# A change to a kernel

A Trainium2 kernel in Tile for eight cores. Each change is traced through the code before it is run; then its result is given, and at the end why.

## The inputs

From the reference program:

~~~python
D_MODEL = 2048
BATCH = 1
SEQ = 512
DEPTH = 1
MIX_WIDTH = D_MODEL
ATTN_WIDTH = MIX_WIDTH // 2
DELTA_WIDTH = MIX_WIDTH - ATTN_WIDTH
ATTN_HEAD_DIM = 64
N_ATTN_HEADS = ATTN_WIDTH // ATTN_HEAD_DIM
N_KV_HEADS = N_ATTN_HEADS // 4
GQA_GROUP = N_ATTN_HEADS // N_KV_HEADS
WINDOW = 128
ATTN_BLOCK = 128
NEG_INF = -1e30
N_BUCKETS = 32
MAX_DISTANCE = 128
DELTA_HEAD_DIM = 128
N_DELTA_HEADS = DELTA_WIDTH // DELTA_HEAD_DIM
CONV_WIDTH = 4
CHUNK = 64
D_FF = 4 * D_MODEL
DN_ALPHA = (2.0 * DEPTH) ** 0.25
DN_BETA = (8.0 * DEPTH) ** -0.25
LN_EPS = 1e-5
RMS_EPS = 1e-6
COL_ATTN_Q = N_ATTN_HEADS * ATTN_HEAD_DIM
COL_ATTN_KV = N_KV_HEADS * ATTN_HEAD_DIM
COL_DELTA_QKV = 3 * DELTA_WIDTH
COL_DELTA_SCALAR = N_DELTA_HEADS
COL_DELTA_Z = DELTA_WIDTH
N_IN_COLS = COL_ATTN_Q + 2 * COL_ATTN_KV + COL_DELTA_QKV + 2 * COL_DELTA_SCALAR + COL_DELTA_Z
kernel_name = "hymba_swa_sink_gdn_deepnorm"
_drawn_inputs = setup_float32
def setup_float32(seed: int = 0) -> dict:
    key = jax.random.key(0)
    ks = jax.random.split(key, 16)
    f32 = jnp.float32
    x = jax.random.normal(ks[0], (BATCH, SEQ, D_MODEL), f32)
    w_in = jax.random.normal(ks[1], (DEPTH, D_MODEL, N_IN_COLS), f32) * D_MODEL ** -0.5
    conv_w = jax.random.normal(ks[2], (DEPTH, CONV_WIDTH, 1, COL_DELTA_QKV), f32) * CONV_WIDTH ** -0.5
    a_log = jnp.log(jax.random.uniform(ks[3], (DEPTH, N_DELTA_HEADS), f32, 1.0, 16.0))
    dt = jnp.exp(jax.random.uniform(ks[4], (DEPTH, N_DELTA_HEADS), f32, math.log(1e-3), math.log(1e-1)))
    dt_bias = dt + jnp.log(-jnp.expm1(-dt))
    delta_norm_w = 1.0 + 0.02 * jax.random.normal(ks[5], (DEPTH, DELTA_HEAD_DIM), f32)
    attn_sinks = 0.5 * jax.random.normal(ks[6], (DEPTH, N_ATTN_HEADS), f32)
    rel_bias = 0.5 * jax.random.normal(ks[7], (N_BUCKETS, N_ATTN_HEADS), f32)
    w_o = jax.random.normal(ks[8], (DEPTH, MIX_WIDTH, D_MODEL), f32) * (MIX_WIDTH ** -0.5 * DN_BETA)
    ln1_g = 1.0 + 0.02 * jax.random.normal(ks[9], (DEPTH, D_MODEL), f32)
    ln1_b = 0.02 * jax.random.normal(ks[10], (DEPTH, D_MODEL), f32)
    w_up = jax.random.normal(ks[11], (DEPTH, D_MODEL, D_FF), f32) * D_MODEL ** -0.5
    w_down = jax.random.normal(ks[12], (DEPTH, D_FF, D_MODEL), f32) * (D_FF ** -0.5 * DN_BETA)
    ln2_g = 1.0 + 0.02 * jax.random.normal(ks[13], (DEPTH, D_MODEL), f32)
    ln2_b = 0.02 * jax.random.normal(ks[14], (DEPTH, D_MODEL), f32)
    return {"x": x, "w_in": w_in, "conv_w": conv_w, "a_log": a_log, "dt_bias": dt_bias,
            "delta_norm_w": delta_norm_w, "attn_sinks": attn_sinks, "rel_bias": rel_bias,
            "w_o": w_o, "ln1_g": ln1_g, "ln1_b": ln1_b, "w_up": w_up, "w_down": w_down,
            "ln2_g": ln2_g, "ln2_b": ln2_b}
def setup_float32(seed=0):
    import zlib
    import numpy as np
    out = dict(_drawn_inputs(seed))
    spreads = {}
    factors = {'delta_norm_w': 8.0,
     'attn_sinks': 32.018,
     'ln1_g': 2.673,
     'ln1_b': 2.728,
     'ln2_g': 7.702,
     'ln2_b': 7.738,
     'rel_bias': 4.371}
    for name, (base, spread) in spreads.items():
        noise = np.random.default_rng([zlib.crc32(name.encode()), seed]).standard_normal(out[name].shape)
        drawn = base * np.exp(spread * noise) if base else spread * noise
        out[name] = __import__('jax').numpy.asarray(drawn.astype(out[name].dtype))
    for name, factor in factors.items():
        out[name] = (out[name] * factor).astype(out[name].dtype)
    return out
def setup_inputs():
    return {k: jnp.asarray(v).astype(jnp.bfloat16) for k, v in setup_float32(0).items()}
~~~

## The kernel

This version passes the check below.

~~~python
import math
import ml_dtypes
import numpy as np
import concourse.bass as bass
from concourse import mybir
AF = mybir.ActivationFunctionType
ALU = mybir.AluOpType
AX = mybir.AxisListType
BF = mybir.dt.bfloat16
F32 = mybir.dt.float32
ALL = ("core_a", "core_b", "hbm")
GROUPS = [list(range(8))]
S = 512
D = 2048
KT = 16
T = 128
NP = S // T
NC = T // 128
SL_D = (0.15, 0.5, 0.8, 0.3)
SL_A = (1.0, 1.2, 1.5, 1.5)
SL_O = (0.0, 0.3, 1.0, 1.5)
ALPHA = 2.0 ** 0.25
LN_EPS = 1e-5
RMS_EPS = 1e-6
def input_shard_spec():
    return {
        "a_log": (None, ALL),
        "dt_bias": (None, ALL),
        "attn_sinks": (None, ALL),
        "rel_bias": (None, ALL),
        "w_o": (None, None, ALL),
        "ln1_g": (None, ALL),
        "ln1_b": (None, ALL),
        "w_up": (None, None, ALL),
        "w_down": (None, ALL, None),
    }
def _bucket(n):
    n = np.maximum(n, 0)
    nf = np.maximum(n, 1).astype(np.float32)
    large = 16 + (np.log(nf / np.float32(16)) / np.float32(math.log(8.0)) * np.float32(16)).astype(np.int32)
    return np.where(n < 16, n, np.minimum(large, 31))
def _consts():
    i = np.arange(128)
    row, col = i[:, None], i[None, :]
    ident = (row == col).astype(np.float32)
    anti = (row == 127 - col).astype(np.float32)
    mats = [ident, np.ones((128, 128), np.float32), np.full((128, 128), 1.0 / 128, np.float32)]
    for a, b in ((0, 1), (1, 3), (3, 5), (5, 7)):
        m = (row // (1 << b) == col // (1 << b)) & (row // (1 << a) < col // (1 << a))
        mats.append(-m.astype(np.float32))
    mats.append((row <= col).astype(np.float32))
    mats.append(anti)
    mats.append((np.arange(256)[None, :] == 112 + row % 16).astype(np.float32))
    hi = np.float32(ml_dtypes.bfloat16(ALPHA))
    mats += [ident * hi, ident * (np.float32(ALPHA) - hi)]
    cb = np.concatenate(mats, axis=1).astype(ml_dtypes.bfloat16)
    mask_t = np.where(row <= col, 0.0, -1e30).astype(np.float32)
    blk8 = (row % 16 == col % 16) / float(D)
    cf = np.concatenate([mask_t, blk8], axis=1).astype(np.float32)
    oh = np.zeros((33, 384), np.float32)
    for m in range(384):
        dist = 255 - m
        if 0 <= dist < 128:
            oh[int(_bucket(np.array([dist]))[0]), m] = 8.0
        else:
            oh[32, m] = -8e30
    sel = (i[None, :] // 16 == np.arange(8)[:, None]).astype(ml_dtypes.bfloat16)
    return cb, cf, oh.astype(ml_dtypes.bfloat16), sel
def kernel(tc, ins, outs):
    nc = tc.nc
    out = outs[0]
    x = ins["x"][0]
    w_in = ins["w_in"][0].rearrange("(k p) n -> p k n", p=128)
    cb_np, cf_np, oh_np, sel_np = _consts()
    sel_d = nc.inline_tensor(sel_np, "selc")
    cb_d, cf_d, oh_d = nc.inline_tensor(cb_np, "cbc"), nc.inline_tensor(cf_np, "cfc"), nc.inline_tensor(oh_np, "ohc")
    from contextlib import ExitStack, nullcontext
    with ExitStack() as es:
        cp = es.enter_context(tc.sbuf_pool(name="cp", bufs=1))
        wp = es.enter_context(tc.sbuf_pool(name="wp", bufs=2))
        ps = es.enter_context(tc.psum_pool(name="ps", bufs=1))
        ep = es.enter_context(tc.sbuf_pool(name="ep", bufs=1))
        dp = es.enter_context(tc.tile_pool(name="dp", bufs=1, space=bass.MemoryType.DRAM))
        def const(shape, dt, name):
            return cp.tile(shape, dt, name=name)
        single = {"un", "xf", "xg", "mr", "oa", "yg", "junk", "nu", "sp", "PP", "dts"}
        def work(shape, dt, name, bufs=None):
            return wp.tile(shape, dt, name=name, bufs=bufs or (1 if name in single else 2))
        def psum(kind, shape, name, dt=F32):
            return ps.tile(shape, dt, name=name, tag=kind, bufs={"mm": 3, "cv": 1, "dl": 2, "at": 1, "op": 1}[kind])
        last_in = {}
        def chain(ptile, first, last):
            key = id(ptile)
            if key in last_in:
                tc.add_manual_dep(
                    first.ins, last_in[key][1].ins.name,
                    mybir.DependencyInfo(mybir.DependencyClass.NoSync, mybir.DependencyReason.DATA),
                    reason="accumulation groups in one bank run one after another",
                )
            last_in[key] = (ptile, last)
        def group(ptile, out_ap, pairs):
            first = None
            n = len(pairs)
            for j, (l, r) in enumerate(pairs):
                m = nc.tensor.matmul(out_ap, lhsT=l, rhs=r, start=(j == 0), stop=(j == n - 1))
                first = first or m
            chain(ptile, first, m)
        def act(o, i, f, **kw):
            nc.scalar.activation(out=o, in_=i, func=f, **kw)
        def silu(o, e, c, src=None):
            act(e, c if src is None else src, AF.Exp, scale=-1.0)
            nc.vector.tensor_scalar(out=e, in0=e, scalar1=1e18, scalar2=None, op0=ALU.min)
            act(e, e, AF.Ln, bias=1.0)
            act(e, e, AF.Exp, scale=-1.0)
            nc.gpsimd.tensor_tensor(out=o, in0=c, in1=e, op=ALU.mult)
        cb = const([128, 13, 128], BF, "cb")
        cf = const([128, 2, 128], F32, "cf")
        ident, ones, ones128, trib, anti = (cb[:, j, :] for j in (0, 1, 2, 7, 8))
        mask_t, blk8 = (cf[:, j, :] for j in range(2))
        pick = cb[:, 9:11, :].rearrange("p a b -> p (a b)")
        xT012 = ep.tile([128, KT, 3 * T], BF, name="xT012")
        xT3 = ep.tile([128, KT, T], BF, name="xT3")
        xsh = const([128, 256], BF, "xsh")
        xl = const([128, 2, T], BF, "xl")
        def xT(p):
            return xT3 if p == 3 else xT012[:, :, p * T:(p + 1) * T]
        pid = nc.sync.partition_id()
        pid_a = nc.scalar.partition_id()
        pid_v = nc.vector.partition_id()
        pid_g = nc.gpsimd.partition_id()
        wup = [const([128, 4, 1024], BF, f"wup{q}") for q in range(4)]
        xtok = [wup[2 + b // 2][:, 2 * (b % 2):2 * (b % 2) + 2, :].rearrange("p a b -> p (a b)") for b in range(NP)]
        def load_x(b, parts=1):
            w = D // parts
            return [
                (xtok[b][:, j * w:(j + 1) * w], x[b * 128:(b + 1) * 128, j * w:(j + 1) * w]) for j in range(parts)
            ]
        paced_loads = []
        def paced(o, i):
            ld = nc.sync.dma_start(out=o, in_=i)
            if len(paced_loads) > 2:
                tc.add_manual_dep(
                    ld.ins, paced_loads[-3].ins.name,
                    mybir.DependencyInfo(mybir.DependencyClass.Sync, mybir.DependencyReason.DATA),
                    reason="at most three loads in flight",
                )
            paced_loads.append(ld)
        def load_w(name, off, width, p, ld):
            t = ep.tile([128, KT, 128], BF, name=name, tag=name, bufs=1)
            for k in range(0, KT, 8):
                ld(t[:, k:k + 8, :], w_in[:, k:k + 8, bass.ds(p * width + off, 128)])
            return t
        sy, sc_q, gp = nc.sync, nc.scalar, nc.gpsimd
        cbv = cb_d[:, :].rearrange("p (a b) -> p a b", b=128)
        cfv = cf_d[:, :].rearrange("p (a b) -> p a b", b=128)
        (x0a, x0b), = (load_x(0, 2),)
        sy.dma_start(out=cb[:, 0:1, :], in_=cbv[:, 0:1, :])
        sy.dma_start(out=x0a[0], in_=x0a[1])
        sy.dma_start(out=x0b[0], in_=x0b[1])
        for o, i in load_x(1):
            sy.dma_start(out=o, in_=i)
        sy.dma_start(out=xsh[:], in_=x[384:512, bass.ds(pid * 256, 256)])
        nc.scalar.preload_act_table_set("natural_log_exp_and_others")
        zero = const([128, 128], BF, "zero")
        nc.vector.memset(zero[:], 0.0)
        kvh = nc.sync.snap(pid // 2)
        rows = const([12, 128], BF, "rows")
        rows2 = const([5, 128], BF, "rows2")
        cwv = ins["conv_w"][0, :, 0, :].rearrange("t (s c) -> s t c", s=3)
        gp.dma_start(out=rows[:], in_=cwv[:, :, bass.ds(pid_g * 128, 128)])
        rb = const([33, 2], BF, "rb")
        nc.vector.memset(rb[32:33, :], 1.0)
        gp.dma_start(out=rb[0:32, :], in_=ins["rel_bias"][:, :])
        oh = const([33, 384], BF, "oh")
        gp.dma_start(out=oh[:], in_=oh_d[:, :])
        sc_b = const([128, 4], BF, "sc_b")
        wab = const([128, KT, 16], BF, "wab")
        wk = load_w("wk", 1536 + 1024, 128, pid, paced)
        sy.dma_start(out=sc_b[:, 0:1], in_=ins["a_log"][:, :].to_broadcast([128, 1]))
        sy.dma_start(out=sc_b[:, 1:2], in_=ins["dt_bias"][:, :].to_broadcast([128, 1]))
        sy.dma_start(out=sc_b[:, 2:4], in_=ins["attn_sinks"][:, :].to_broadcast([128, 2]))
        for o, i in load_x(2):
            sy.dma_start(out=o, in_=i)
        wq = load_w("wq", 1536, 128, pid, paced)
        sy.dma_start(out=wab[:], in_=w_in[:, :, 4608:4624])
        sy.dma_start(out=cf[:, 0:1, :], in_=cfv[:, 0:1, :])
        sy.dma_start(out=cb[:, 1:8, :], in_=cbv[:, 1:8, :])
        wv = load_w("wv", 1536 + 2048, 128, pid, paced)
        sy.dma_start(out=rows2[0:1, :], in_=ins["delta_norm_w"][:, :])
        sy.dma_start(out=rows2[1:3, :], in_=ins["ln1_g"][0].rearrange("(c p) -> c p", p=128))
        sy.dma_start(out=rows2[3:5, :], in_=ins["ln1_b"][0].rearrange("(c p) -> c p", p=128))
        wtok = ep.tile([128, KT, 130], BF, name="wtok")
        paced(o=wtok[:, :, 0:64], i=w_in[:, :, bass.ds(kvh * 64 + 1024, 64)])
        paced(o=wtok[:, :, 64:128], i=w_in[:, :, bass.ds(kvh * 64 + 1280, 64)])
        wqa = load_w("wqa", 0, 128, pid, paced)
        wz = load_w("wz", 4624, 128, pid, paced)
        sy.dma_start(out=cb[:, 8:13, :], in_=cbv[:, 8:13, :])
        sy.dma_start(out=cf[:, 1:2, :], in_=cfv[:, 1:2, :])
        wo = const([128, KT, 256], BF, "wo")
        l2s = const([8, 2, 256], BF, "l2s")
        sy.dma_start(out=l2s[:, 0, :], in_=ins["ln2_g"][0].rearrange("(d f) -> d f", d=8))
        sy.dma_start(out=l2s[:, 1, :], in_=ins["ln2_b"][0].rearrange("(d f) -> d f", d=8))
        sel8 = const([8, 128], BF, "sel8")
        sy.dma_start(out=sel8[:], in_=sel_d[:, :])
        def load_rest():
            wov = ins["w_o"][0].rearrange("(k p) n -> p k n", p=128)
            for h in range(4):
                paced(wo[:, h * 4:(h + 1) * 4, :], wov[:, h * 4:(h + 1) * 4, :])
            for q in range(4):
                upv = ins["w_up"][0, q * 512:(q + 1) * 512, :].rearrange("(k p) n -> p k n", p=128)
                for h in range(4):
                    paced(wup[q][:, h, :], upv[:, h, :])
            load_down(((6, "xtok"), (7, "xtok")))
        epsr = const([128, 3], F32, "epsr")
        nc.vector.memset(epsr[:, 0:1], RMS_EPS)
        nc.vector.memset(epsr[:, 1:2], 128.0 * RMS_EPS)
        nc.vector.memset(epsr[:, 2:3], LN_EPS)
        avg = const([16, 128], BF, "avg")
        nc.vector.memset(avg[:], 1.0 / D)
        dt0 = const([128, 2], F32, "dt0")
        nc.vector.memset(dt0[:], 0.0)
        vec = const([128, 17], F32, "vec")
        cw = vec[:, 0:12].rearrange("p (s t) -> p s t", t=4)
        dnw = vec[:, 12:13]
        l1 = vec[:, 13:17].rearrange("p (a c) -> p a c", c=2)
        diag = const([128, 3, 4, 128], BF, "diag")
        sc = const([128, 4], F32, "sc")
        nea = const([128, 1], F32, "nea")
        nsink = const([128, 2], F32, "nsink")
        rvec = const([2, 384], BF, "rvec")
        brev = const([128, 2, 256], BF, "brev")
        rdram = dp.tile([2, 384], BF, name="rdram")
        def setup(after):
            p_v = psum("op", [128, 12], "p_v", BF)
            nc.tensor.transpose(p_v[:], rows[:], ident[0:12, 0:12])
            with tc.issue_after(after):
                nc.vector.tensor_copy(out=vec[:, 0:12], in_=p_v[:])
                for s in (1, 0, 2):
                    for t in range(4):
                        (nc.gpsimd if s == 2 else nc.vector).tensor_scalar(out=diag[:, s, t, :], in0=ident, scalar1=vec[:, 4 * s + t:4 * s + t + 1], scalar2=None, op0=ALU.mult)
                nc.vector.tensor_copy(out=sc[:], in_=sc_b[:])
                nc.vector.tensor_copy(out=dt0[:, 0:1], in_=sc[:, 1:2])
                nc.vector.tensor_scalar(out=nsink[:], in0=sc[:, 2:4], scalar1=-1.0, scalar2=None, op0=ALU.mult)
                act(nea[:], sc[:, 0:1], AF.Exp)
                nc.vector.tensor_scalar(out=nea[:], in0=nea[:], scalar1=-1.0, scalar2=None, op0=ALU.mult)
        def setup_bias(after):
            p_r = psum("at", [2, 384], "p_r")
            group(p_r, p_r[:], [(rb[:], oh[:])])
            with tc.issue_after(after):
                nc.vector.tensor_copy(out=rvec[:], in_=p_r[:])
            nc.gpsimd.dma_start(out=rdram[:], in_=rvec[:])
            rd_ap = rdram[:]
            nc.gpsimd.dma_start(
                out=brev[:],
                in_=bass.AP(tensor=rd_ap.tensor, offset=rd_ap.offset, ap=[[1, 128], [384, 2], [1, 256]]),
            )
        gy = const([128, 2, T + 2], BF, "gy")
        gyA = const([128, 8, 2, T + 2], BF, "gyA")
        def setup_vec():
            p_v = psum("op", [128, 5], "p_v2", BF)
            nc.tensor.transpose(p_v[:], rows2[:], ident[0:5, 0:5])
            nc.vector.tensor_copy(out=vec[:, 12:17], in_=p_v[:])
            nc.vector.tensor_copy(out=gy[:, :, T:T + 2], in_=vec[:, 13:17].rearrange("p (a c) -> p c a", c=2))
        def setup_tok():
            for j in range(2):
                nc.vector.tensor_scalar(
                    out=wtok[:, :, 128 + j:129 + j], in0=wab[:, :, bass.ds(pid_v + 8 * j, 1)],
                    scalar1=1.0 - 2.0 * j, scalar2=None, op0=ALU.mult,
                )
        raw = const([128, 3, 3 + S], BF, "raw")
        nc.vector.memset(raw[:, :, 0:3], 0.0)
        qz = const([128, 2, S], BF, "qz")
        nc.vector.memset(qz[:], 0.0)
        kk = const([128, S], BF, "kk")
        vk = const([128, 4, 2, 2, 64], BF, "vk")
        l2 = const([128, 2, 256], F32, "l2")
        qkt = const([128, 2, 3, 128], BF, "qkt")
        xiy = const([128, 2, 3, 128], BF, "xiy")
        for j in range(2):
            nc.gpsimd.tensor_copy(out=qkt[:, j, 2, :], in_=ident)
            nc.gpsimd.tensor_copy(out=xiy[:, j, 1, :], in_=ident)
        state = {"s": None, "done": -1, "end": -1, "pre": -1, "att": -1, "x1": None, "ln": None, "open": 0, "busy_at": False, "busy_op": False}
        arrive = {
            "x": [3.8, 5.4, 10.2, 10.3], "x3": 21.2, "k1": 7.0, "k": 8.5, "q1": 11.7, "q": 13.0, "v1": 16.7, "ab": 15.4, "v": 18.2, "kk": 22.0, "tv": 22.6, "qa": 25.5, "z": 28.4,
        }
        tasks = []
        clock = {"t": 0.0}
        def spawn(prio, gen, delay=0.0, at=0.0, slack=0.0):
            tasks.append([prio, max(clock["t"] + delay, at), gen, slack])
        def run():
            while tasks:
                ready = [t for t in tasks if t[1] <= clock["t"] + 1e-9]
                if not ready:
                    clock["t"] = min(t[1] for t in tasks)
                    continue
                t = min(ready, key=lambda e: e[0])
                try:
                    pe, lat, at = next(t[2])
                except StopIteration:
                    tasks.remove(t)
                    continue
                clock["t"] += pe
                t[1] = max(clock["t"] + lat + (t[3] if lat > 0.3 else 0.0), at)
        def fill(ptile, out_ap, pairs, each, step=2, half=0):
            first = None
            n = len(pairs)
            for j, (l, r) in enumerate(pairs):
                m = nc.tensor.matmul(out_ap, lhsT=l, rhs=r, start=(j == 0), stop=(j == n - 1))
                first = first or m
                if j % step == step - 1 and j < n - 1:
                    yield each * step, 0, half if j == n // 2 - 1 else 0
            chain(ptile, first, m)
        def enter():
            while state["open"] > (1 if state["x1"] is None else 0):
                yield 0, 0.1, 0
            state["open"] += 1
        M128 = 0.066
        G16 = 2 * M128
        def inproj(p):
            t0 = p * T
            ts = slice(t0, t0 + T)
            ar = arrive
            if p < 3:
                for hf in range(2):
                    pt = psum("mm", [128, 8, 128], "pt_x", BF)
                    for j in range(8):
                        k = hf * 8 + j
                        nc.tensor.transpose(pt[:, j, :], xtok[p][:, k * 128:(k + 1) * 128], ident)
                    dst = xT(p)[:, hf * 8:(hf + 1) * 8, :]
                    if hf == 0:
                        ev = nc.vector.tensor_copy(out=dst, in_=pt[:])
                        yield 0.53, 0, 0
                    else:
                        nc.scalar.copy(out=dst, in_=pt[:])
                        state["ev"] = ev.ins
                        if p == 2:
                            setup(ev.ins)
                            setup_bias(ev.ins)
                        yield 0.53, 1.1, ar["k1"]
            else:
                pt = psum("mm", [128, 2, T], "pt_x", BF)
                for j in range(2):
                    nc.tensor.transpose(pt[:, j, :], xsh[:, j * 128:(j + 1) * 128], ident)
                nc.vector.tensor_copy(out=xl[:], in_=pt[:])
                spread(xT3[:].rearrange("p (r c) t -> p r c t", c=2), xl[:], "R p c t -> S p R c t", stream="o1")
                load_rest()
                yield 0.13, 0, ar["x3"]
            u = work([128, 2], F32, "u", bufs=4)
            R = {"need": 2, "mixT": work([128, 2, T], BF, "mixT", bufs=4)}
            for sl_, w, half, nxt in ((1, wk, "k", "q1"), (0, wq, "q", "ab" if p == 0 else "v1"), (2, wv, "v", "tv")):
                yield from enter()
                pm = psum("mm", [128, T], "pm_in")
                yield from fill(pm, pm[:], [(w[:, k, :], xT(p)[:, k, :]) for k in range(KT)], M128, half=ar[half])
                ev = nc.vector.tensor_copy if sl_ == 0 and p > 1 else nc.scalar.copy
                ev(out=raw[:, sl_, 3 + t0:3 + t0 + T], in_=pm[:])
                state["open"] -= 1
                if p == 0 and sl_ == 0:
                    setup_tok()
                yield G16, 0, ar[nxt]
                if p == 0 and sl_ == 0:
                    pt = psum("mm", [128, 2], "pm_ab")
                    group(pt, pt[:], [(xT(p)[:, k, :], wtok[:, k, 128:130]) for k in range(KT)])
                    nc.vector.tensor_tensor(out=u[:], in0=pt[:], in1=dt0[:], op=ALU.add)
                    spawn(1, delta(p, R, u), 0.5, slack=SL_D[p])
                    yield 0.4, 0, ar["v1"]
                if sl_ == 2:
                    spawn(1.5 + 0.1 * p, vconv(p, R), 0.5)
            spare = p == 0 and not state["busy_at"]
            if not spare:
                yield from enter()
            pt = psum("at" if spare else "mm", [128, 130], "pm_v")
            n = 128 if p == 0 else 130
            yield from fill(pt, pt[:, 0:n], [(xT(p)[:, k, :], wtok[:, k, 0:n]) for k in range(KT)], M128)
            if p > 0:
                nc.vector.tensor_tensor(out=u[:], in0=pt[:, 128:130], in1=dt0[:], op=ALU.add)
                spawn(1 + 0.1 * p, delta(p, R, u), 0.8, slack=SL_D[p])
            nc.vector.tensor_copy(
                out=vk[:, p], in_=pt[:, 0:128].rearrange("p (a f) -> p a f", a=2).unsqueeze(2).to_broadcast([128, 2, 2, 64]),
            )
            if not spare:
                state["open"] -= 1
            yield G16, 0, ar["qa"]
            if p == 0:
                setup_vec()
            yield from enter()
            pt = psum("mm", [128, 256], "pm_qa")
            yield from fill(pt, pt[:, 0:128], [(wqa[:, k, :], xT(p)[:, k, :]) for k in range(KT)], M128)
            group(pt, pt[:, 128:256], [(vk[:, p, 0, :, :].rearrange("p a f -> p (a f)"), ident)])
            nc.scalar.copy(out=qz[0:64, 0, ts], in_=pt[0:64, 0:128])
            nc.scalar.copy(out=qz[64:128, 1, ts], in_=pt[64:128, 0:128])
            nc.vector.tensor_copy(out=kk[:, ts], in_=pt[:, 128:256])
            state["open"] -= 1
            yield G16, 0, ar["z"]
            spawn(2 + 0.1 * p, attention(p, R), 1.6, slack=SL_A[p])
            yield from enter()
            pt = psum("mm", [128, 128], "pm_z")
            yield from fill(pt, pt[:], [(wz[:, k, :], xT(p)[:, k, :]) for k in range(KT)], M128)
            z = work([128, T], BF, "zraw", bufs=4)
            nc.scalar.copy(out=z[:], in_=pt[:])
            state["open"] -= 1
            R["z"] = z
            yield G16, 0, 0
        def vconv(p, R):
            t0 = p * T
            pv = psum("mm" if state["busy_op"] else "op", [128, T], "p_cv")
            group(pv, pv[:], [(raw[:, 2, t0 + t:t0 + t + 128], diag[:, 2, t, :]) for t in range(4)])
            ev = work([128, T], BF, "ev")
            slv = work([128, T], BF, "slv", bufs=4)
            vc = work([128, T], BF, "vc")
            nc.vector.tensor_copy(out=vc[:], in_=pv[:])
            silu(slv[:], ev[:], vc[:], pv[:])
            R["v"] = slv
            yield 0.27, 0, 0
        def finish_mix(p, R, delay):
            R["need"] -= 1
            if R["need"] == 0:
                spawn(0.01 * p, out_proj(p, R["mixT"]), delay, slack=SL_O[p])
        def delta(p, R, u):
            t0 = p * T
            mixT = R["mixT"]
            while state["end"] < p - 2 or state["pre"] < p - 1:
                yield 0, 0.3, 0
            p_c = psum("cv", [128, 2, T], "p_c")
            for s in (1, 0):
                group(p_c, p_c[:, s, :], [(diag[:, s, t, :], raw[:, s, t0 + t:t0 + t + T]) for t in range(4)])
            nu = work([128, 2], F32, "nu")
            nc.vector.scalar_tensor_tensor(out=nu[:], in0=u[:], scalar=-1.0, in1=u[:], op0=ALU.mult, op1=ALU.min)
            act(nu[:], nu[:], AF.Exp)
            act(nu[:], nu[:], AF.Ln, bias=1.0)
            sp = work([128, 2], F32, "sp")
            nc.vector.scalar_tensor_tensor(out=sp[:], in0=u[:], scalar=0.0, in1=nu[:], op0=ALU.max, op1=ALU.add)
            gh = work([128, 2], BF, "gh")
            nc.vector.tensor_scalar(out=gh[:, 0:1], in0=sp[:, 0:1], scalar1=nea[:], scalar2=None, op0=ALU.mult)
            nc.vector.scalar_tensor_tensor(out=gh[:, 1:2], in0=sp[:, 0:1], scalar=nea[:], in1=gh[:, 0:1], op0=ALU.mult, op1=ALU.subtract)
            beta = work([128, 1], F32, "beta")
            ec = work([128, 2, T], BF, "ec")
            sl = work([128, 2, T], BF, "sl")
            act(ec[:], p_c[:], AF.Exp, scale=-1.0)
            act(beta[:], sp[:, 1:2], AF.Exp, scale=-1.0)
            nc.vector.tensor_scalar(out=ec[:], in0=ec[:], scalar1=1e18, scalar2=None, op0=ALU.min)
            act(ec[:], ec[:], AF.Ln, bias=1.0)
            act(ec[:], ec[:], AF.Exp, scale=-1.0)
            yield 0.53, 0.8, 0
            D = psum("dl", [128, 4, 128], "p_d")
            Df = D[:].rearrange("p a b -> p (a b)")
            group(D, Df[:, 128:129], [(trib, gh[:, j:j + 1]) for j in range(2)])
            group(D, Df[:, 0:128], [(gh[:, j:j + 1].to_broadcast([128, 128]), trib) for j in range(2)])
            gc = work([128, 2], F32, "gc")
            nc.vector.tensor_copy(out=gc[:], in_=Df[:, 127:129])
            dts = work([128, 128], F32, "dts")
            nc.vector.scalar_tensor_tensor(out=dts[:], in0=Df[:, 0:128], scalar=gc[:, 1:2], in1=mask_t, op0=ALU.subtract, op1=ALU.add)
            nc.vector.tensor_tensor(out=sl[:], in0=p_c[:], in1=ec[:], op=ALU.mult)
            sq = work([128, 2, T], BF, "sq")
            nc.vector.tensor_tensor(out=sq[:], in0=sl[:], in1=sl[:], op=ALU.mult)
            egl = work([128, 2], F32, "egl")
            act(egl[:], gc[:], AF.Exp)
            gl, eg = egl[:, 0:1], egl[:, 1:2]
            egb = work([128, T], BF, "egb")
            act(egb[:], Df[:, 0:128], AF.Exp)
            yield 0.2, 1.7, 0
            p_n = psum("cv", [128, 2, T], "p_n")
            group(p_n, p_n[:], [(ones, sq[:])])
            lnn = work([128, 2, T], F32, "lnn")
            act(lnn[:], p_n[:], AF.Ln, bias=epsr[:, 0:1])
            rn = work([128, 2, T], BF, "rn")
            act(rn[:], lnn[:], AF.Exp, scale=-0.5)
            qk = qkt[:, p % 2, :, :]
            nc.vector.tensor_tensor(out=qk[:, 0:2, :], in0=sl[:], in1=rn[:], op=ALU.mult)
            qT, kT = qk[:, 0, :], qk[:, 1, :]
            dt_ = work([128, 128], BF, "dt_")
            act(dt_[:], dts[:], AF.Exp)
            yield 0.13, 1.8, 0
            p_k = psum("cv", [128, 3, 128], "p_k")
            group(p_k, p_k[:], [(kT, qk)])
            am = work([128, 128], BF, "am")
            nc.vector.scalar_tensor_tensor(out=am[:], in0=p_k[:, 1, :], scalar=beta[:], in1=dt_[:], op0=ALU.mult, op1=ALU.mult)
            lev = work([128, 4, 128], BF, "lev")
            nc.vector.tensor_tensor(out=lev[:], in0=cb[:, 3:7, :], in1=am[:].unsqueeze(1).to_broadcast([128, 4, 128]), op=ALU.mult)
            xy = xiy[:, p % 2]
            X, Y = xy[:, 0, :], xy[:, 2, :]
            nc.vector.tensor_tensor(out=Y, in0=ident, in1=lev[:, 0, :], op=ALU.add)
            kb = work([128, 128], BF, "kb")
            act(kb[:], p_k[:, 2, :], AF.Copy, scale=eg)
            kdl = work([128, 1], F32, "kdl")
            act(kdl[:], gc[:, 1:2], AF.Exp, scale=-1.0, bias=gc[:, 0:1])
            kd = work([128, 128], BF, "kd")
            act(kd[:], p_k[:, 2, :], AF.Copy, scale=kdl[:])
            yield 0.2, 1.5, 0
            state["pre"] = p
            group(D, D[:, 2, :], [(Y, ident)])
            at_ = work([128, 128], BF, "at_")
            nc.vector.tensor_tensor(out=at_[:], in0=p_k[:, 0, :], in1=dt_[:], op=ALU.mult)
            nc.scalar.copy(out=X, in_=D[:, 2, :])
            yield 0.07, 0.65, 0
            for l in range(1, 4):
                N = lev[:, l, :]
                group(D, D[:, 0, :], [(N, X)])
                group(D, D[:, 1, :], [(X, N)])
                PP = work([128, 2, 128], BF, "PP")
                nc.scalar.copy(out=PP[:], in_=D[:, 0:2, :])
                P, PT = PP[:, 0, :], PP[:, 1, :]
                yield 0.13, 0.75, 0
                group(D, D[:, 2, :], [(PT, P)])
                group(D, D[:, 3, :], [(P, Y)])
                QW = work([128, 2, 128], BF, "QW")
                nc.vector.tensor_tensor(out=QW[:], in0=D[:, 2:4, :], in1=xy[:, 1:3, :], op=ALU.add)
                Q, WT = QW[:, 0, :], QW[:, 1, :]
                if l == 1:
                    qd = work([128, T], BF, "qd")
                    nc.vector.tensor_tensor(out=qd[:], in0=qT, in1=egb[:], op=ALU.mult)
                yield 0.13, 0.8, 0
                group(D, D[:, 1, :], [(Q, WT)])
                if l < 3:
                    group(D, D[:, 0, :], [(WT, Q)])
                    nc.scalar.copy(out=xy[:, 0:3:2, :], in_=D[:, 0:2, :])
                else:
                    nc.scalar.copy(out=Y, in_=D[:, 1, :])
                yield 0.13, 0.75, 0
            while state["done"] < p - 1 or "z" not in R or "v" not in R:
                yield 0, 0.3, 0
            st = state["s"]
            prs = [(Y, R["v"][:])]
            if st is not None:
                group(D, D[:, 0, :], [(kb[:], Y)])
                wT = work([128, 128], BF, "wT")
                act(wT[:], D[:, 0, :], AF.Copy, scale=-1.0)
                prs.append((wT[:], st[:]))
                yield 0.07, 0.6, 0
            group(D, D[:, 3, :], prs)
            vn = work([128, 128], BF, "vn")
            nc.vector.tensor_scalar(out=vn[:], in0=D[:, 3, :], scalar1=beta[:], scalar2=None, op0=ALU.mult)
            ez = work([128, T], BF, "ez")
            zs = work([128, T], BF, "zs")
            zg = work([128, T], BF, "zg")
            silu(zs[:], ez[:], R["z"][:])
            nc.gpsimd.tensor_scalar(out=zg[:], in0=zs[:], scalar1=dnw, scalar2=None, op0=ALU.mult)
            yield 0.13, 0.6, 0
            prs = [(vn[:], at_[:])]
            if st is not None:
                prs.insert(0, (st[:], qd[:]))
            po = D[:, 2, :]
            group(D, po, prs)
            if p < NP - 1:
                group(D, D[:, 1, :], [(kd[:], vn[:])])
                sn = work([128, 128], BF, "sn", bufs=3)
                if st is None:
                    nc.vector.tensor_copy(out=sn[:], in_=D[:, 1, :])
                else:
                    nc.vector.scalar_tensor_tensor(out=sn[:], in0=st[:], scalar=gl, in1=D[:, 1, :], op0=ALU.mult, op1=ALU.add)
                state["s"] = sn
            state["done"] = p
            so = work([128, T], BF, "so")
            act(so[:], po, AF.Square)
            yield 0.2, 0.8, 0
            group(D, D[:, 0, :], [(ones128, so[:])])
            lno = work([128, T], F32, "lno")
            act(lno[:], D[:, 0, :], AF.Ln, bias=epsr[:, 1:2])
            ro = work([128, T], BF, "ro")
            act(ro[:], lno[:], AF.Exp, scale=-0.5)
            gate = work([128, T], BF, "gate")
            nc.vector.tensor_tensor(out=gate[:], in0=ro[:], in1=zg[:], op=ALU.mult)
            nc.vector.tensor_tensor(out=mixT[:, 1, :], in0=po, in1=gate[:], op=ALU.mult)
            yield 0.07, 0.3, 0
            finish_mix(p, R, 0.9)
            yield 0, 0.9, 0
            state["end"] = p
        def attention(b, R):
            mixT = R["mixT"]
            k0 = 128 if b == 0 else 0
            while state["att"] < b - 1:
                yield 0, 0.3, 0
            state["busy_at"] = True
            p_l = psum("at", [128, 2, 256], "p_l")
            for h in range(2):
                group(p_l, p_l[:, h, k0:256], [
                    (anti, brev[:, h, k0:256]),
                    (qz[:, h, b * 128:(b + 1) * 128], kk[:, b * 128 - 128 + k0:(b + 1) * 128]),
                ])
            mx = work([128, 2], F32, "mx")
            nc.vector.tensor_reduce(out=mx[:], in_=p_l[:, :, k0:256], axis=AX.X, op=ALU.max)
            nm = work([128, 2], F32, "nm")
            nc.vector.scalar_tensor_tensor(out=nm[:], in0=mx[:], scalar=-0.125, in1=nsink[:], op0=ALU.mult, op1=ALU.min)
            pe = work([128, 2, 256], BF, "pe")
            rs = work([128, 2], F32, "rs")
            for h in range(2):
                act(pe[:, h, k0:256], p_l[:, h, k0:256], AF.Exp, scale=0.125, bias=nm[:, h:h + 1], accum_out=rs[:, h:h + 1])
            es_ = work([128, 2], F32, "es_")
            nc.vector.tensor_tensor(out=es_[:], in0=sc[:, 2:4], in1=nm[:], op=ALU.add)
            act(es_[:], es_[:], AF.Exp)
            nc.vector.tensor_tensor(out=rs[:], in0=rs[:], in1=es_[:], op=ALU.add)
            nc.vector.reciprocal(out=rs[:], in_=rs[:])
            dr = work([128, 2, 128], BF, "dr")
            for h in range(2):
                nc.vector.tensor_scalar(out=dr[:, h, :], in0=ident, scalar1=rs[:, h:h + 1], scalar2=None, op0=ALU.mult)
            yield 0.5, 3.6, 0
            halves = [1] if b == 0 else [0, 1]
            p_p = psum("at", [128, 2, 2, 128], "p_p")
            for j in halves:
                for h in range(2):
                    group(p_p, p_p[:, j, h, :], [(pe[:, h, j * 128:(j + 1) * 128], dr[:, h, :])])
            pt = work([128, 2, 2, 128], BF, "pt")
            nc.vector.tensor_copy(out=pt[:, halves[0]:2], in_=p_p[:, halves[0]:2])
            yield 0.27, 0.8, 0
            p_av = psum("at", [128, 2, 128], "p_av")
            group(p_av, p_av[:], [(vk[:, b - 1 + j, 1, :, :], pt[:, j, :, :]) for j in halves])
            nc.scalar.copy(out=mixT[0:64, 0, :], in_=p_av[0:64, 0, :])
            nc.scalar.copy(out=mixT[64:128, 0, :], in_=p_av[64:128, 1, :])
            yield 0.27, 0.3, 0
            finish_mix(b, R, 0.3)
            yield 0, 0.8, 0
            state["att"] = b
        def spread(dst, src, pattern, kind="repeat", stream=None, **kw):
            reads = [src] if kind == "reduce" else []
            with tc.collective(replica_groups=GROUPS, shared_outs=[dst], shared_ins=reads, sems=1, stream=stream) as cc:
                (r,) = cc.sems
                inc = cc.remote_dma_broadcast_einops(dst, src, remote_sem=r, **{kind: pattern}, **kw)
                cc.wait_inc(r, inc, acquire=[dst], acquire_for_writing=reads)
        def out_proj(p, mixT):
            ts = slice(p * T, (p + 1) * T)
            sm = f"o{p % 2}"
            mixA = work([128, 8, 2, T], BF, "mixA")
            if p == 1:
                while state["x1"] is None:
                    yield 0, 0.3, 0
                with tc.issue_after(state["x1"]):
                    spread(mixA[:], mixT[:], "R p c t -> S p R c t", stream=sm)
            else:
                spread(mixA[:], mixT[:], "R p c t -> S p R c t", stream=sm)
            yield 0, 3.0, 0
            state["busy_op"] = True
            p_y = psum("op", [128, 512], "p_yo")
            p_yv = p_y[:, 0:256].rearrange("p (c t) -> p c t", c=2)
            for c in range(2):
                yield from fill(p_y, p_yv[:, c, :], [
                    (wo[:, kind * 8 + r, c * 128:(c + 1) * 128], mixA[:, r, kind, :]) for kind in range(2) for r in range(8)
                ], M128)
                if c == 0:
                    yield G16, 0, 0
            y = work([128, 2, T], F32, "y")
            nc.vector.scalar_tensor_tensor(out=y[:], in0=xT(p)[:, bass.ds(pid_v * 2, 2), :], scalar=ALPHA, in1=p_yv, op0=ALU.mult, op1=ALU.add)
            if p == 0:
                nc.vector.tensor_scalar(out=gy[:, 0, 0:T], in0=y[:, 0, :], scalar1=l1[:, 0, 0:1], scalar2=None, op0=ALU.mult)
                act(gy[:, 1, 0:T], y[:, 1, :], AF.Copy, scale=l1[:, 0, 1:2])
                spread(gyA[:], gy[:], "R p c t -> S p R c t", stream="b1")
                state["x1"] = [i for i in nc.cur_bb.bb.instructions if "Trigger" in type(i).__name__][-1]
                spawn(4, mlp(0, gyA), 3.6)
            yb = work([128, 2, 2, T], BF, "yb")
            act(yb[:, 1], y[:], AF.Square)
            nc.vector.tensor_copy(out=yb[:, 0], in_=y[:])
            yield G16, 1.5, 0
            group(p_y, p_y[:, 256:512].rearrange("p (j t) -> p j t", j=2), [(ones, yb[:, :, c, :]) for c in range(2)])
            st = work([1, 2, 2 * T], BF, "st")
            nc.vector.tensor_copy(out=st[:, 0, :], in_=p_y[0:1, 256:512])
            nc.vector.tensor_tensor(out=st[:, 1, :], in0=p_y[0:1, 256:512], in1=st[:, 0, :], op=ALU.subtract)
            sta = work([16, 2 * T], BF, "sta")
            spread(sta[:], st[:], "R p j f -> S (R p j) f", stream=sm)
            yield 0.27, 2.5 if p else 4.0, 0
            p_mu = psum("op", [128, 2, T], "p_mu")
            group(p_mu, p_mu[:].rearrange("p j t -> p (j t)"), [(avg[:], sta[:])])
            mu = work([128, T], F32, "mu")
            with tc.issue_after(pending["dve"]) if "dve" in pending else nullcontext():
                nc.vector.tensor_copy(out=mu[:], in_=p_mu[:, 0, :])
            m2 = work([128, T], F32, "m2")
            act(m2[:], mu[:], AF.Square)
            var = work([128, T], F32, "var")
            nc.vector.tensor_tensor(out=var[:], in0=p_mu[:, 1, :], in1=m2[:], op=ALU.subtract)
            if p > 0:
                nc.vector.tensor_tensor(out=y[:], in0=y[:], in1=mu[:].unsqueeze(1).to_broadcast([128, 2, T]), op=ALU.subtract)
            act(var[:], var[:], AF.Ln, bias=epsr[:, 2:3])
            rstd = work([128, T], F32, "rstd")
            act(rstd[:], var[:], AF.Exp, scale=-0.5)
            if p == 0:
                state["ln"] = mu, rstd
                yield 0.27, 0, 0
                return
            nc.vector.tensor_tensor(out=y[:], in0=y[:], in1=rstd[:].unsqueeze(1).to_broadcast([128, 2, T]), op=ALU.mult)
            x1 = work([128, 2, T], BF, "x1")
            nc.vector.tensor_scalar(out=x1[:, 0, :], in0=y[:, 0, :], scalar1=l1[:, 0, 0:1], scalar2=l1[:, 1, 0:1], op0=ALU.mult, op1=ALU.add)
            act(x1[:, 1, :], y[:, 1, :], AF.Identity, scale=l1[:, 0, 1:2], bias=l1[:, 1, 1:2])
            x1A = work([128, 8, 2, T], BF, "x1A")
            spread(x1A[:], x1[:], "R p c t -> S p R c t", stream=sm)
            spawn(4 + 0.1 * p, mlp(p, x1A), 5.3)
            yield 0.27, 0, 0
        wdn = [None] * 8
        pending = {}
        def behind(kind):
            return tc.issue_after(pending.pop(kind)) if kind in pending else nullcontext()
        def load_down(tags, after=None):
            for n, (f, tag) in enumerate(tags):
                wdn[f] = ep.tile([128, 2048], BF, name=f"wdn{f}", tag=tag, bufs=2 if tag == "xtok" else 1)
                if after is not None and n < 2:
                    nc.vector.tensor_copy(out=wdn[f][0:1, 0:2048:1024], in_=after)
                for h in range(2):
                    paced(wdn[f][:, h * 1024:(h + 1) * 1024], ins["w_down"][0, f * 128:(f + 1) * 128, h * 1024:(h + 1) * 1024])
        def mlp(p, x1A):
            xs = work([128, 2, 8, 16], BF, "xs")
            own = x1A[:, :, :, bass.ds((pid_v if p else pid_g) * 16, 16)].rearrange("p r c t -> p c r t")
            W = T + 2 if p == 0 else T
            if p == 0:
                load_down(tuple(enumerate(("wk", "wq", "wv", "wkk", "wqa", "wz"))), x1A[0:1, 0, 0, 0:2])
            else:
                nc.vector.tensor_copy(out=xs[:], in_=own)
            hT = work([128, 8, T], BF, "hT")
            for f2 in range(4):
                if p == 1 and f2 == 2:
                    p_l2 = psum("at", [128, 512], "p_l2")
                    group(p_l2, p_l2[:], [(sel8[:], l2s[:].rearrange("p a f -> p (a f)"))])
                    nc.vector.tensor_copy(out=l2[:].rearrange("p a f -> p (a f)"), in_=p_l2[:])
                pu = psum("mm", [128, 2, W], "pu")
                for j in range(2):
                    f = f2 * 2 + j
                    yield from fill(pu, pu[:, j, :], [(wup[k // 4][:, k % 4, f * 128:(f + 1) * 128], x1A[:, k // 2, k % 2, :]) for k in range(KT)], M128)
                    if j and p == 0:
                        while state["ln"] is None:
                            yield 0, 0.2, 0
                        mu, rstd = state["ln"]
                        cd = work([128, 2, 2], F32, "cd")
                        nc.vector.tensor_copy(out=cd[:], in_=pu[:, :, T:T + 2])
                        un = work([128, 2, T], F32, "un")
                        for i in range(2):
                            nc.vector.scalar_tensor_tensor(out=un[:, i, :], in0=mu[:], scalar=cd[:, i, 0:1], in1=pu[:, i, 0:T], op0=ALU.mult, op1=ALU.subtract)
                        nc.vector.tensor_tensor(out=un[:], in0=un[:], in1=rstd[:].unsqueeze(1).to_broadcast([128, 2, T]), op=ALU.mult)
                        rl = work([128, 2, T], BF, "rl")
                        for i in range(2):
                            act(rl[:, i, :], un[:, i, :], AF.Relu, scale=-1.0, bias=cd[:, i, 1:2])
                        nc.vector.tensor_tensor(out=hT[:, f - 1:f + 1, :], in0=rl[:], in1=rl[:], op=ALU.mult)
                    elif j:
                        rl = work([128, 2, T], BF, "rl")
                        with behind("act") if f2 < 3 else nullcontext():
                            act(rl[:], pu[:], AF.Relu)
                        with behind("dve") if f2 < 3 else nullcontext():
                            nc.vector.tensor_tensor(out=hT[:, f - 1:f + 1, :], in0=rl[:], in1=rl[:], op=ALU.mult)
                    yield G16, 0, 0
            if p == 0:
                shape = [128, 2, 8, 16]
                mu, rstd = (t[:, bass.ds(pid_g * 16, 16)] for t in state["ln"])
                g_, b_ = (x1A[:, :, :, T + i:T + i + 1].rearrange("p r c t -> p c r t").to_broadcast(shape) for i in range(2))
                xf, xg = (wp.tile(shape, F32, name=nm, tag=tag, bufs=bufs) for nm, tag, bufs in (("xf", "y2", 2), ("xg", "yg", 1)))
                mr = work([128, 16], F32, "mr")
                nc.gpsimd.tensor_tensor(out=mr[:], in0=mu, in1=rstd, op=ALU.mult)
                nc.gpsimd.tensor_tensor(out=xf[:], in0=own, in1=rstd.unsqueeze(1).unsqueeze(1).to_broadcast(shape), op=ALU.mult)
                nc.gpsimd.tensor_tensor(out=xg[:], in0=g_, in1=mr[:].unsqueeze(1).unsqueeze(1).to_broadcast(shape), op=ALU.mult)
                nc.gpsimd.tensor_tensor(out=xf[:], in0=xf[:], in1=xg[:], op=ALU.subtract)
                nc.gpsimd.tensor_tensor(out=xs[:], in0=xf[:], in1=b_, op=ALU.add)
            sm = f"b{p % 2}"
            final = p == NP - 1
            zz = work([128, 8, 256], BF, "zz")
            if final:
                za = wp.tile([128, D], BF, name="za", tag="mixA", bufs=2)
            else:
                zr = work([128, 256], BF, "zr")
            cuts = [0, 512, 1024, 1536, 1792, 2048] if final else [0, 512, 1024, 1536, 2048]
            zf = zz[:].rearrange("p a b -> p (a b)")
            early = []
            if p == 0:
                for lo, hi in zip(cuts[:2], cuts[1:3]):
                    pd = psum("mm", [128, 512], "pd")
                    early.append(pd)
                    for f in range(6):
                        nc.tensor.matmul(pd[:], lhsT=hT[:, f, :], rhs=wdn[f][:, lo:hi], start=(f == 0), stop=False)
                        yield 4 * M128, 0, 0
            for n, (lo, hi) in enumerate(zip(cuts, cuts[1:])):
                each = (hi - lo) / 128 * M128
                if n < len(early):
                    pd = early[n]
                    for f in (6, 7):
                        nc.tensor.matmul(pd[:], lhsT=hT[:, f, :], rhs=wdn[f][:, lo:hi], start=False, stop=(f == 7))
                        if f == 6:
                            yield each, 0, 0
                else:
                    pd = psum("mm", [128, hi - lo], "pd")
                    yield from fill(pd, pd[:], [(hT[:, f, :], wdn[f][:, lo:hi]) for f in range(8)], each, 1)
                if n % 2 == 0:
                    with behind("act"):
                        nc.scalar.copy(out=zf[:, lo:hi], in_=pd[:])
                else:
                    with behind("dve"):
                        nc.vector.tensor_copy(out=zf[:, lo:hi], in_=pd[:])
                if final:
                    spread(za[:, lo:hi], zf[:, lo:hi], "R (S t) f -> S (R t) f", "rearrange", stream=f"q{n}", sizes={"t": 16})
                elif n == 3:
                    spread(zr[:], zz[:], "R (S t) d f -> S (d t) f", "reduce", stream=sm, op=ALU.add, sizes={"t": 16})
                yield each, 0, 0
            st2 = work([128, 2], F32, "st2")
            if final:
                pzs = [psum(kind, [128, 256], f"p_z{kind}") for kind in ("op", "at")]
                ops = [(xs[:, j].rearrange("p r t -> p (r t)"), cb[:, 11 + h, :], j) for h in range(2) for j in range(2)]
                for i, pz in enumerate(pzs):
                    for n, (l, r, j) in enumerate(ops):
                        nc.tensor.matmul(pz[:, j * 128:(j + 1) * 128], lhsT=l, rhs=r, start=(n == 0), stop=False)
                for d in range(8):
                    for i, pz in enumerate(pzs):
                        nc.tensor.matmul(
                            pz[:], lhsT=pick[:, 112 - 16 * d:240 - 16 * d], rhs=za[:, d * 256:(d + 1) * 256],
                            start=False, stop=(d == 7),
                        )
                y2 = pzs[1]
                nc.vector.reduce_sum(out=st2[:, 0:1], in_=y2[:], axis=AX.X)
                junk = work([128, 256], BF, "junk")
                act(junk[:], pzs[0][:], AF.Square, accum_out=st2[:, 1:2])
            else:
                p_x1 = psum("at", [128, 2, 128], "p_x1", BF)
                for j in range(2):
                    nc.tensor.transpose(p_x1[:, j, :], xs[:, j].rearrange("p r t -> p (r t)"), ident)
                x1t = work([128, 256], BF, "x1t")
                nc.scalar.copy(out=x1t[:], in_=p_x1[:].rearrange("p a b -> p (a b)"))
                yield 0.14, (11.0, 9.0, 7.0, 0)[p], 0
                y2 = work([128, 256], F32, "y2")
                dv = nc.vector.scalar_tensor_tensor(out=y2[:], in0=x1t[:], scalar=ALPHA, in1=zr[:], op0=ALU.mult, op1=ALU.add, accum_out=st2[:, 0:1])
                junk = work([128, 256], BF, "junk")
                sq_ = nc.scalar.activation(out=junk[:], in_=y2[:], func=AF.Square, accum_out=st2[:, 1:2])
                if True:
                    pending["dve"], pending["act"] = dv.ins, sq_.ins
            yield 0, 5.5, 0
            ms = psum("dl" if final else "at", [128, 2], "p_ms")
            group(ms, ms[:], [(blk8, st2[:])])
            mm_ = work([128, 2], F32, "mm_")
            nc.vector.tensor_copy(out=mm_[:], in_=ms[:])
            v2 = work([128, 1], F32, "v2")
            nc.vector.scalar_tensor_tensor(out=v2[:], in0=mm_[:, 0:1], scalar=mm_[:, 0:1], in1=mm_[:, 1:2], op0=ALU.mult, op1=ALU.subtract)
            act(v2[:], v2[:], AF.Ln, scale=-1.0, bias=epsr[:, 2:3])
            r2 = work([128, 1], F32, "r2")
            act(r2[:], v2[:], AF.Exp, scale=-0.5)
            yg = work([128, 256], F32, "yg")
            nc.vector.scalar_tensor_tensor(out=yg[:], in0=y2[:], scalar=mm_[:, 0:1], in1=l2[:, 0, :], op0=ALU.subtract, op1=ALU.mult)
            ob = work([128, 256], BF, "ob")
            nc.vector.scalar_tensor_tensor(out=ob[:], in0=yg[:], scalar=r2[:], in1=l2[:, 1, :], op0=ALU.mult, op1=ALU.add)
            oa = work([128, 8, 256], BF, "oa")
            parts = 4 if final else 1
            w = 8 // parts
            for j in range(parts):
                spread(
                    oa[:, j * w:(j + 1) * w, :], ob[j * w * 16:(j + 1) * w * 16, :], "R (d t) f -> S (R t) d f",
                    stream=f"q{j}" if final else sm, sizes={"t": 16},
                )
                (nc.scalar if j % 2 else nc.sync).dma_start(
                    out=out[0, p * 128:(p + 1) * 128, j * w * 256:(j + 1) * w * 256],
                    in_=oa[:, j * w:(j + 1) * w, :].rearrange("p r f -> p (r f)"),
                )
            yield 0.02, 0, 0
        with tc.manual_schedule(engines={mybir.EngineType.PE}):
            p_w = psum("cv", [128, 128], "p_w")
            for j in range(25):
                nc.tensor.matmul(p_w[:], lhsT=zero[:], rhs=zero[:], start=True, stop=True)
            for p in range(NP):
                spawn(3 + 0.1 * p, inproj(p), at=arrive["x"][p])
            run()
~~~

## The check

Each version is built for the chip and then run in the instruction-level simulator with its race detector on. The run must end, and the outputs must be finite and agree with the reference within bounds. A version can fail by a data race, a semaphore race, a deadlock, NaN or inf, wrong values, a read of memory that it has not written, or a refusal by the build. The simulator fills memory that was never written with NaN and refuses most reads of bytes that still belong to an earlier tile. Tile gives a tile its slot at its first write; tiles of one tag take their slots in the order in which the code first writes them, while other ready work may be reordered; a deadlock over slots is found when the kernel is built. The race detector takes semaphore waits and drains, with what follows from them, as order. Queue order serves between TensorE's matmuls and transposes, except in the row-tile case below; on another engine it does not order a compute instruction's write after an earlier compute instruction's read, whatever the distance. It also counts as data races, when nothing orders them, two engines on one PSUM bank and 32-partition quadrant, reads included; two matmuls from different row tiles of one tiling mode into one bank and quadrant; and two Pool instructions in which different Q7 cores both read or both write the same 16 partitions, the cores being counted from each operand's start partition. A wait on an engine's compute instruction covers its earlier compute instructions. Most reads of SBUF or PSUM bytes last written under another tensor's name are refused, padding included.

## Change 1, to the kernel above

~~~diff
--- before.py
+++ after.py
@@ -16,7 +16,7 @@
 T = 128
 NP = S // T
 NC = T // 128
-SL_D = (0.15, 0.5, 0.8, 0.3)
+SL_D = (0.1, 0.3, 0.8, 0.3)
 SL_A = (1.0, 1.2, 1.5, 1.5)
 SL_O = (0.0, 0.3, 1.0, 1.5)
 ALPHA = 2.0 ** 0.25
~~~

### Trace

1. The single hunk changes `SL_D` from `(0.15, 0.5, 0.8, 0.3)` to `(0.1, 0.3, 0.8, 0.3)`. It is passed as `slack=SL_D[p]` when `delta(p, R, u)` is spawned. It alters no shape, index, pool or operand. It alters the order in which `run()` emits code, which is the TensorE order under `tc.manual_schedule`. The PSUM tags mm (3 slots), dl (2), and cv, at and op (1 each) may be entered in another order.

2. What slack does: `t[1] = max(clock["t"] + lat + (t[3] if lat > 0.3 else 0.0), at)`. Each delta step with a latency above 0.3 shrinks by 0.05 for p=0 and 0.2 for p=1. Counting the yields of p=1: four front steps, one for X, nine for three levels, then wT, vn, po and the closing 0.9, about 18. So delta(1) ends about 3.5 model units earlier, and delta(0) about 0.8 earlier.

3. Can cv be re-entered wrongly? Delta waits on `state["pre"] < p - 1`, and pre is set after p_k's users except at_, which is in that same chunk. The next p_c follows a complete chunk. For dl, `state["end"] < p - 2` keeps two D tiles at most. Both are guarded by state, not by times.

4. Can mm overflow? `enter()` admits two open fills, one after x1 exists. The transposes, vconv and pm_ab fill and drain within one chunk. The two early pd tiles exist only after mlp(0)'s four f2 rounds, when input projections should be past. No new holder appears.

5. Tag at: p_l, p_p, p_av, p_x1 and p_ms are each written and evacuated without a yield between, so an order change leaves no held slot.

6. Tag op is different. `p_y = psum("op", ...)` is held over both fills and over `yield G16, 1.5, 0`, because the statistics matmul writes it afterwards. `p_mu` takes the same single slot after `yield 0.27, 2.5 ...`. Is there a guard between two out_proj generators? `busy_op` only redirects vconv; for p=1 there is a wait on x1; for p=2 and 3 nothing. If p_mu(2) or p_y(3) is emitted while the other's p_y is open, it waits for a release that needs a later matmul of the same in-order TensorE stream.

7. Out_proj 0 and 1: delta(0) starts at about 15.9 and ends near 37. p_y(0) starts near 40, x1 exists near 42, and p_mu(0) comes near 48. Delta(1) starts near 25.5 (tok at 22.6, then the second fill, plus 0.8). Before the change it ends near 55, after it near 51.5, so p_y(1) starts near 55. That is still clear of p_mu(0).

8. Out_proj 1 and 2: delta(2) starts once end reaches 0, near 37.5, and with slack 0.8 takes about 33 plus contention, giving a spawn near 73. p_mu(1) is near 62. Clear.

9. Out_proj 2 and 3: delta(3) waits for `state["end"]` to reach 1. Its own length with slack 0.3 is 1.63+2.2+2.23+2.0+1.02+10.8+4.6, about 24.4, plus about 2 of contention. Before: 55.5+26.5 = 82, against 74 for delta(2), a spawn gap near 8. After: delta(3) starts 3.5 earlier and delta(2) 0.8 earlier, so the gap is near 5.5. If delta(3) were instead held by `state["done"] < p - 1`, the gap would be smaller still.

10. What gap is needed? From p_y(2)'s start to p_mu(2): fills 2.11, 1.5+1.0, statistics 0.27, 2.5+1.0, about 8.4. p_y(3) begins at the spawn gap plus 0.5, since `SL_O` is 1.5 against 1.0. So the gap must be at least about 7.9. The old one just meets it; 5.5 gives p_y(3) at about +6.0, before p_mu(2) at +8.4.

11. Following it: p_y(2)'s statistics come at about +4.6, so p_y(3) gets the slot. Its fills run to +8.1 and its statistics wait until +11.1. p_mu(2), priority 0.02, is emitted at about +8.4, inside that span. Its matmul needs the op slot, held by p_y(3), whose last matmul stands behind it on TensorE. This is a cycle. Could attention(3) delay out_proj(3)? Its chain ends near 70, so it does not.

12. Weighing: no race or value fault is visible, as the tiles' dependencies follow from accesses. The ranked fault is the cycle over the single op slot between out_proj(2) and out_proj(3), found while building. The uncertainty is the hand estimate of contention, about one or two units against a shortfall of roughly 2.4. The forecast is a deadlock.

Verdict before the run: it deadlocks (chance of passing: 30 in 100).

### Result

The version deadlocked.

~~~text
concourse.bass_interp.DeadlockException: Deadlock detected!
Tile p_mu_2185 (needed by I-2186, InstMatmult from kernel.py::105) is waiting for a slot of tag 'op' of pool 'ps' (bufs=1); all of that tag's slots are held by p_yo_2178.
If the tiles on a line above must be live at the same time, raise bufs= for their tag or give some of them another tag.
Core 0, ins I-2188, InstTensorCopy from kernel.py::662 deadlocked waiting for instruction I-2186, InstMatmult from kernel.py::105 to complete in instruction I-2188
Core 0, ins I-2190, InstActivation from kernel.py::109 deadlocked waiting for instruction I-2188, InstTensorCopy from kernel.py::662 to complete in instruction I-2190
Core 0, ins I-2192, InstTensorTensor from kernel.py::666 deadlocked waiting for instruction I-2186, InstMatmult from kernel.py::105 to complete in instruction I-2192
Core 0, ins I-2192, InstTensorTensor from kernel.py::666 deadlocked waiting for instruction I-2190, InstActivation from kernel.py::109 to complete in instruction I-2192
Core 0, ins I-2192, InstTensorTensor from kernel.py::666 deadlocked waiting for instruction I-2188, InstTensorCopy from kernel.py::662 to start in instruction I-2192
Core 0, ins I-2193, InstTensorTensor from kernel.py::668 deadlocked waiting for instruction I-2188, InstTensorCopy from kernel.py::662 to complete in instruction I-2193
Core 0, ins I-2194, InstActivation from kernel.py::109 deadlocked waiting for instruction I-2192, InstTensorTensor from kernel.py::666 to complete in instruction I-2194
Core 0, ins I-2196, InstActivation from kernel.py::109 deadlocked waiting for instruction I-2194, InstActivation from kernel.py::109 to complete in instruction I-2196
Core 0, ins I-2197, InstTensorTensor from kernel.py::676 deadlocked waiting for instruction I-2196, InstActivation from kernel.py::109 to complete in instruction I-2197
Core 0, ins I-2197, InstTensorTensor from kernels/tile_own_0c0ceb12
~~~

## Trying a fix

Step 11 found it: p_mu_2185 waits in I-2186 for the one slot of tag op, held by p_yo_2178. I-2193 is the p > 0 subtraction, so a later block, likely 2, is waiting. One repair is a guard from p_y through p_mu, independent of slack.

~~~diff
--- before.py
+++ after.py
@@ -628,4 +628,7 @@
                 spread(mixA[:], mixT[:], "R p c t -> S p R c t", stream=sm)
             yield 0, 3.0, 0
+            while state.get("op_taken", False):
+                yield 0, 0.3, 0
+            state["op_taken"] = True
             state["busy_op"] = True
             p_y = psum("op", [128, 512], "p_yo")
@@ -665,4 +668,5 @@
             var = work([128, T], F32, "var")
             nc.vector.tensor_tensor(out=var[:], in0=p_mu[:, 1, :], in1=m2[:], op=ALU.subtract)
+            state["op_taken"] = False
             if p > 0:
                 nc.vector.tensor_tensor(out=y[:], in0=y[:], in1=mu[:].unsqueeze(1).to_broadcast([128, 2, T]), op=ALU.subtract)
~~~

A later out_proj cannot take p_y until the earlier one has emitted p_mu and both its readers, so no op holder depends on a matmul behind the waiting one. The holder advances by model time alone, so the polling ends. No tile or slot is added, and SL_D stays as changed. The remaining risk is another order-dependent holder, such as the final at tile against p_ms of block 2, though that order has a margin of several units. Chance of passing: 77 in 100.

The patched version passed the check.

The run confirms that the guard removes the deadlock in the check; the patched version was not run on a chip. It does not settle the block numbers or margins. The patch cures the fault and keeps the new `SL_D`. It gives up filling the next block's `p_y` while the open block waits for `p_mu`. The last block's `at` tile in `pzs`, held over `yield 0, 5.5, 0`, still has no such guard.

## Why change 1 failed

Under `tc.manual_schedule`, TensorE keeps the order that `run()` emits. A tile that waits for a single slot must therefore not stand before a matmul that the slot's holder still needs. The rule comes from `"op": 1` in `psum` together with that fixed order. Before the change only the emission times, set in part by `SL_D`, kept the blocks' `p_y` and `p_mu` apart; no state guard did.

On a chip. The build stops while the instructions are being ordered, so no program exists and nothing reaches a chip.

The trace in hindsight. Steps 6 and 11 decided it: the single `op` slot held across yields, then `p_mu` emitted inside another block's open `p_y`. The block numbers were not confirmed, so steps 7 to 10 and the times in step 11 remain hand estimates, step 9's gap of 5.5 and step 10's 7.9 included. With the guard, the order of `p_y` and `p_mu` between blocks no longer rests on the slack values. The run shows this for the new `SL_D` only, and other slack values could still disturb a tag that has no guard.

Step 5 is right about the five tiles that it names, but its conclusion, "so an order change leaves no held slot", is false. For p=0 the `at` tile of `pm_v` may be filled by `yield from fill(...)`, which yields after every second matmul except the last, and only then copied out. In the last block the `at` tile of `pzs` is also held, as `y2`, over `yield 0, 5.5, 0`.

Step 4 says that `vconv` and `pm_ab` fill and drain in one chunk, which the code bears out. Its account of `mm` is incomplete, though: `mlp` holds `pu` and its later `pd` tiles across the yields of `fill` without calling `enter()`, and the step does not count them.

To carry over. When a change alters emission times in a generator-driven TensorE order, check every PSUM tag whose tiles stay live across a yield, and compare the tiles that can be open at once with the tag's slots. With one slot, a second tile is already too many. If only estimated times, not a state guard, keep one tile too many from being emitted in between, list the overlaps of the generators that use the tag, or add the guard.
